# A change to a kernel

A Trainium2 kernel in Tile. Each change is traced through the code before it is run; then its result is given, and at the end why.

## The inputs

From the reference program:

~~~python
D_MODEL = 1024
BATCH = 1
SEQ = 256
DEPTH = 2
GRID_W = 64
CTX_LEN = 256
D_MIX = D_MODEL
HEAD_DIM = 64
POOL_GROUPS = 4
POOL_WINDOWS = (2, 4, 8, 16)
POOL_DIM = D_MIX // 4
POOL_GROUP_DIM = POOL_DIM // POOL_GROUPS
NA_HEADS = (D_MIX - POOL_DIM) // 2 // HEAD_DIM
NA_DIM = NA_HEADS * HEAD_DIM
NA_KH = 8
NA_KW = 16
RET_HEADS = (D_MIX - POOL_DIM - NA_DIM) // HEAD_DIM
RET_DIM = RET_HEADS * HEAD_DIM
RET_CHUNK = 128
D_FF = 2816
CONV_W = 3
ROPE_BASE = 10000.0
ROT_QUARTER = HEAD_DIM // 4
EPS = 1e-6
NEG_INF = -1e30
IN_SIZES = (POOL_DIM, NA_DIM, NA_DIM, NA_DIM, RET_DIM, RET_DIM, RET_DIM, RET_DIM)
IN_DIM = sum(IN_SIZES)
SPLIT_POINTS = tuple(int(s) for s in np.cumsum(IN_SIZES)[:-1])
GROUP_WIDTH = D_MODEL // 2
GROUP_HEADS = GROUP_WIDTH // HEAD_DIM
RW_HEADS = GROUP_HEADS
RW_DIM = GROUP_WIDTH
DECAY_LORA = 64
AAA_LORA = 64
GATE_LORA = 128
RW_GN_EPS = 64e-5
MLA_HEADS = GROUP_HEADS
MLA_NOPE = HEAD_DIM
MLA_ROPE = HEAD_DIM // 2
MLA_V = HEAD_DIM
TOP_K = 2
def setup_inputs(seed=0):
    out = dict(first_inputs(seed))
    for name, value in second_inputs(seed + 1).items():
        if name != "x":
            out[name + "_2"] = value
    return out
def setup_inputs(seed=0):
    import zlib
    import numpy as np
    out = dict(_drawn_inputs(seed))
    spreads = {}
    factors = {'na_rpb': 5.777, 'ret_gn_g': 3.933, 'mla_qnorm_0_2': 3.989, 'rw_lnx_b_0_2': 2.743}
    for name, (base, spread) in spreads.items():
        noise = np.random.default_rng([zlib.crc32(name.encode()), seed]).standard_normal(out[name].shape)
        drawn = base * np.exp(spread * noise) if base else spread * noise
        out[name] = __import__('jax').numpy.asarray(drawn.astype(out[name].dtype))
    for name, factor in factors.items():
        out[name] = (out[name] * factor).astype(out[name].dtype)
    return out
~~~

## The kernel

This version passes the check below. Parts that the changes do not touch are left out, as marked.

~~~python
from contextlib import ExitStack
import numpy as np
import concourse.bass as bass
import concourse.tile as tile
from concourse import mybir
from concourse._compat import with_exitstack
F32 = mybir.dt.float32
F32R = mybir.dt.float32r
AF = mybir.ActivationFunctionType
OP = mybir.AluOpType
AX = mybir.AxisListType
PSUM = bass.MemoryType.PSUM
P = 128
D = 1024
KT = 8
S = 256
DFF = 2816
# ... lines 18 to 23 stand in the diff
B0_AHEAD = {"removal": 30, "decays": 60}
VECS = (
    ("c", 8), ("c_ctx", 8), ("b_mod", 96), ("norm1_g", 16), ("pool_scale", 4), ("ret_gn_g", 6),
    ("norm2_g", 16), ("conv_w", 264), ("conv_b", 88), ("final_g", 8),
    ("norm_mix_0_2", 8), ("shift_mu_0_2", 14), ("rw_w0_0_2", 4), ("rw_a0_0_2", 4), ("rw_kk_0_2", 4),
    ("rw_ka_0_2", 4), ("rw_rk_0_2", 4), ("rw_lnx_g_0_2", 4), ("rw_lnx_b_0_2", 4), ("mla_qnorm_0_2", 2),
    ("mla_kvnorm_0_2", 1), ("norm_ffn_0_2", 8), ("norm_mix_1_2", 8), ("norm_ffn_1_2", 8), ("final_norm_2", 8),
)
VOFF = {}
_o = 0
for _n, _c in VECS:
    VOFF[_n] = _o
    _o += _c
NVEC = _o
def _const_parts():
# ... lines 39 to 41 left out
    out["ident"] = np.eye(P, dtype=f)
# ... lines 43 to 49 left out
    for g, w in enumerate((2, 4, 8, 16)):
# ... lines 51 to 67 left out
    pos = np.arange(S)
    ar = (pos // 64).astype(f)[None] * inv[:, None]
    ac = (pos % 64).astype(f)[None] * inv[:, None]
# ... lines 71 to 83 left out
    sel = np.zeros((P, 8), f)
    for g in range(4):
        sel[32 * g, 2 * g] = 1.0
        sel[32 * g + 2, 2 * g] = 1.0
        sel[32 * g + 1, 2 * g + 1] = 1.0
        sel[32 * g + 3, 2 * g + 1] = 1.0
    out["msel"] = sel
# ... lines 91 to 103 left out
    ang = pos.astype(f)[None] * (f(10000.0) ** (-np.arange(0, 32, 2, dtype=f) / f(32))).astype(f)[:, None]
    out["cosM"] = np.tile(np.cos(ang).astype(f), (8, 1))
    out["sinM"] = np.tile(np.sin(ang).astype(f), (8, 1))
    ang = pos.astype(f)[None] * (f(10000.0) ** (-np.arange(0, 64, 2, dtype=f) / f(64))).astype(f)[:, None]
# ... lines 108 to 118 left out
    out["iota"] = np.tile(np.arange(P, dtype=f), (P, 1))
# ... lines 120 to 125 left out
GROUPS = {
    "com": ("ident", "mean", "blk"),
# ... lines 128 to 130 left out
    "M": ("supper", "ones", "iota", "elow"),
# ... lines 132 to 134 left out
class Rwkv:
    def __init__(self, b, r, k, v, wa, gd, w2a2, g2):
        self.b, self.nc, self.mp = b, b.nc, b.mp
# ... lines 138 to 140 left out
    def X(self, tag):
        return self.b.mk(self.mp, [P, 4, P], F32, tag)
    def padded(self, dst, src, g, ts):
        for par in range(2):
            rows = slice(64 * par, 64 * par + 64)
            self.nc.gpsimd.tensor_copy(dst[rows, par::2], src[rows, 2 * g:2 * g + 2, ts])
    def mm(self, o, l, r):
        self.nc.tensor.matmul(o, l, r, start=True, stop=True)
    def each(self, fn):
        ps = self.b.smps()
# ... lines 151 to 153 left out
    def decays(self):
# ... lines 155 to 157 left out
        sg, a, cum, e0, em = [self.T4(t) for t in ("sg", "a", "cum", "e0", "em")]
        for j in range(4):
# ... lines 160 to 164 left out
            nc.vector.tensor_tensor_scan(cum[:, j], b.c("seg"), sg[:, j], 0.0, op0=OP.mult, op1=OP.add)
        c0 = float(np.exp(-0.5))
        e1 = sg
        nc.vector.tensor_tensor(flat(e1), flat(cum), flat(sg), op=OP.subtract)
        nc.scalar.activation(flat(e0), flat(cum), AF.Exp, scale=-c0)
        nc.scalar.activation(flat(em), flat(cum), AF.Exp, scale=c0)
        nc.scalar.activation(flat(e1), flat(e1), AF.Exp, scale=-c0)
        self.el = b.mk(self.mp, [P, 4, 4], F32, "el")
        nc.vector.tensor_copy(self.el, e0[:, :, 63::64])
        self.a, self.cum, self.e0, self.e1, self.em = a, cum, e0, e1, em
    def removal(self):
        nc, b = self.nc, self.b
        TT = nc.vector.tensor_tensor
        k = self.k
        kn = self.kn = self.T4("kn")
# ... lines 180 to 186 left out
    def keys(self):
        nc, b = self.nc, self.b
        TT = nc.vector.tensor_tensor
        k, a, kn = self.k, self.a, self.kn
# ... lines 191 to 197 left out
        TT(flat(bb), flat(kn), flat(a), op=OP.mult)
        TT(flat(bb), flat(bb), flat(self.em), op=OP.mult)
        TT(flat(kd), flat(kn), flat(self.e1), op=OP.mult)
        self.bb, self.kd = bb, kd
    def blocks(self):
        nc, b, mp = self.nc, self.b, self.mp
# ... lines 204 to 211 left out
        for tt in range(2):
# ... lines 213 to 228 left out
        nc, b, mp = self.nc, self.b, self.mp
        TT = nc.vector.tensor_tensor
# ... lines 231 to 249 left out
        TT = nc.vector.tensor_tensor
        r, k, v = self.r, self.k, self.v
        kb, bon = self.em, self.cum
        TT(flat(bon), flat(r), flat(k), op=OP.mult)
        TT(flat(kb), flat(k), flat(self.em), op=OP.mult)
        TT(flat(r), flat(r), flat(self.e0), op=OP.mult)
# ... lines 256 to 273 left out
    def group(self, g, yt):
        nc, b, mp = self.nc, self.b, self.mp
        TT = nc.vector.tensor_tensor
        mm, each = self.mm, self.each
# ... lines 278 to 281 left out
        X = lambda tag: self.X(tag + str(g))
# ... lines 283 to 286 left out
        for tt in range(2):
# ... lines 288 to 294 left out
                    nc.tensor.transpose(ps[:, i * P:i * P + P], src[:, 2 * g + i, ts], b.c("ident"))
# ... lines 296 to 343 left out
            for c in range(2):
                cs = slice(64 * c, 64 * c + 64)
                ch = 2 * tt + c
# ... lines 347 to 366 left out
                if ch < 3:
                    s3 = sp[:, :P].rearrange("p (j v) -> p j v", j=2)
                    if ch:
                        TT(sg_, s3, sg_, op=OP.add)
                        s3 = sg_
# ... lines 372 to 375 left out
    def finish(self, j, yt):
# ... lines 377 to 386 left out
class Build:
    def __init__(self, ctx, tc, I, taps=None, upto=None):
        self.ctx, self.tc, self.nc, self.I = ctx, tc, tc.nc, I
# ... lines 390 to 396 left out
        self.cs = {}
# ... lines 398 to 400 left out
    def mk(self, pool, shape, dt=F32, tag=None, bufs=None):
        self.n += 1
        kw = {} if bufs is None else {"bufs": bufs}
        return pool.tile(shape, dt, name=f"{tag}_{self.n}", tag=tag, **kw)
    def psum(self, bufs):
        self.px = ExitStack()
        self.psb = bufs
        self.ps = self.px.enter_context(self.tc.tile_pool(name=f"ps{bufs[0]}", bufs=1, space=PSUM, reuse_waits="tile"))
    def mmps(self):
        return self.mk(self.ps, [P, 512], F32, "mm", self.psb[0])
    def smps(self):
        return self.mk(self.ps, [P, 512], F32, "sm", self.psb[1])
    def t2k(self):
        return self.mk(self.wk, [P, 512], F32, "t2k", self.nt2k)
    def c(self, name):
        return self.cs[name]
# ... lines 417 to 426 left out
    def v(self, name, i, n=1):
        o = VOFF[name]
        return self.V[:, o + i:o + i + n]
# ... lines 430 to 435 left out
        nc.vector.tensor_tensor(dl, src, dh.bitcast(F32), op=OP.subtract)
    def load_w(self, src, kt, cols):
        units = []
        for k0, w3, kn in self.load_f(src, kt, cols):
            sub = self.sub
            nsub = -(-kn // (sub // cols))
            st = -(-kn // nsub)
            for s0 in range(0, kn, st):
                sn = min(st, kn - s0)
                wh = self.mk(self.wp, [P, sub], F32R, "wh", self.wbufs[1])
                wl = self.mk(self.wp, [P, sub], F32R, "wl", self.wbufs[1])
                r = lambda t: t[:, :sn * cols].rearrange("p (k c) -> p k c", k=sn)
                self.split(r(wh), r(wl), w3[:, s0:s0 + sn])
                units.append((k0 + s0, sn, r(wh), r(wl)))
        return units
    def load_f(self, src, kt, cols):
        step = min(kt, self.slot // cols)
        for k0 in range(0, kt, step):
            kn = min(step, kt - k0)
# ... lines 455 to 458 left out
    def mm3(self, out, lh, ll, rh, rl, first, last):
        nc = self.nc
        nc.tensor.matmul(out, lh, rh, start=first, stop=False)
        nc.tensor.matmul(out, lh, rl, start=False, stop=False)
        nc.tensor.matmul(out, ll, rh, start=False, stop=last)
    def fm(self, units, c0, act, t0, n, M=P):
        ah, al = act
        ps = self.mmps()
        ks = [(k0 + i, wh[:, i, c0:c0 + M], wl[:, i, c0:c0 + M]) for k0, kn, wh, wl in units for i in range(kn)]
        for i, (k, wh, wl) in enumerate(ks):
            self.mm3(ps[:M, :n], wh, wl, ah[:, k, t0:t0 + n], al[:, k, t0:t0 + n], i == 0, i == len(ks) - 1)
        return ps
    def side(self, ws, act, ns):
        ah, al = act
        ps = [self.mmps() for _ in ws]
        ks = [[(k0 + i, wh[:, i], wl[:, i]) for k0, kn, wh, wl in w for i in range(kn)] for w in ws]
        for i in range(len(ks[0])):
            for o, n, kw in zip(ps, ns, ks):
                k, wh, wl = kw[i]
                self.mm3(o[:, :n], wh, wl, ah[:, k, :n], al[:, k, :n], i == 0, i == len(kw) - 1)
        return ps
    def tm(self, units, c0, n, act, t0):
        ah, al = act
        ps = self.mmps()
        ks = [(k0 + i, wh[:, i, c0:c0 + n], wl[:, i, c0:c0 + n]) for k0, kn, wh, wl in units for i in range(kn)]
        for i, (k, wh, wl) in enumerate(ks):
            self.mm3(ps[:, :n], ah[:, k, t0:t0 + P], al[:, k, t0:t0 + P], wh, wl, i == 0, i == len(ks) - 1)
        return ps
    def rstd(self, src, kts, n, ones, eps, lead=None):
# ... lines 488 to 490 left out
        ps = self.smps()
# ... lines 492 to 516 left out
        ps, out = self.smps(), self.smps()
# ... lines 518 to 533 left out
            self.nc.tensor.matmul(out[:, t * P:t * P + P], cols[:, t:t + 1].to_broadcast([P, P]), self.c("ident"),
                                  start=True, stop=True)
    def first_rstd(self, h):
        nc = self.nc
        ps = self.smps()
# ... lines 539 to 543 left out
        nc.scalar.activation(r, ps, AF.Sqrt, bias=self.eps)
        nc.vector.reciprocal(r, r)
        return r
    def modnorm(self, h, act, streams, gs, sh, rs=None, first=None):
        nc = self.nc
        n = S * len(streams)
        rs = rs if rs is not None else self.rstd(h, KT, n, self.c("mean"), self.eps)
        ah, al = act
        for k in range(KT):
# ... lines 553 to 555 left out
            for i, s in enumerate(streams):
                sl = slice(i * S, i * S + S)
# ... lines 558 to 590 left out
    def mods(self, l, chunks, plain=()):
        nc = self.nc
        for g0 in range(0, len(chunks), 4):
# ... lines 594 to 596 left out
            for gi, ch in enumerate(grp):
                src = self.I["w_mod"][l, ch]
# ... lines 599 to 621 left out
        for ch in chunks:
# ... lines 623 to 643 left out
        for _ in range(n):
# ... lines 645 to 651 left out
        for _ in g:
# ... lines 653 to 697 left out
                nc.tensor.transpose(pt[:, k * P:k * P + P], pr[:, k * P:k * P + P], self.c("ident"))
# ... lines 699 to 709 left out
        nc, I = self.nc, self.I
# ... lines 711 to 745 left out
    def retention(self, l, hp, rq, rk, rv, gate, ns):
# ... lines 747 to 749 left out
        for par in range(2):
# ... lines 751 to 754 left out
            for s in range(ns):
                A = self.mk(self.wk, [P, 4, S], F32, "t4k", 3)
                vts = []
                for ks in ((0, 1) if s == 0 else (1,)):
                    ps = self.smps()
                    for kt in range(2):
                        k0 = ks * S + kt * P
# ... lines 762 to 777 left out
        ps = self.smps()
# ... lines 779 to 794 left out
    def neighborhood(self, l, hp, naq, nak, nav, out, ns):
        nc, I = self.nc, self.I
        raw = self.mk(self.wk, [P, 2, 2, 4, 64], F32, "t4k", 3)
        src = I["rpb"]
# ... lines 799 to 807 left out
        for par in range(2):
# ... lines 809 to 814 left out
            for s in range(ns):
                scs = []
                nk = 4 if s == 0 else 2
                for qt in range(2):
                    q0 = s * S + qt * P
                    ps = self.smps()
                    k0 = 0 if s == 0 else S
# ... lines 822 to 829 left out
    def layer_a(self, l):
        nc, tc, I = self.nc, self.tc, self.I
        ns = 2 if l == 0 else 1
        N = 2 * S
        NX = ns * S
# ... lines 835 to 840 left out
        rs = self.first_rstd(h) if l == 0 else self.rstd(h, KT, N, self.c("mean"), self.eps)
# ... lines 842 to 859 left out
        first = [self.load_w(wq[i], KT, P) for i in lead]
# ... lines 861 to 864 left out
        mp = mx.enter_context(tc.tile_pool(name=f"mix{l}", bufs=1, reuse_waits="tile"))
# ... lines 866 to 885 left out
        first = dict(zip(lead, self.side(first, act, [{0: NX, 6: NX, 12: NX}.get(i, N) for i in lead])))
        pairs = [qk[:2], qk[2:]]
        def pool():
            with tc.tile_pool(name=f"p{l}", bufs=1, reuse_waits="tile") as pp:
# ... lines 890 to 903 left out
        def keep(hp):
# ... lines 905 to 915 left out
            nc.scalar.activation(gate, feat(12 + hp, NX)[:, :NX], AF.Silu)
# ... lines 917 to 930 left out
        for ft in range(KT):
            w = self.load_w(I["w_out"][l, ft], KT, P)
# ... lines 933 to 936 left out
        first = [self.load_w(w_up[i], KT, P) for i in (0, NF, 1)]
        gs, sh = self.gains(l, 1, "norm2_g")
        self.modnorm(h, act, tuple(range(ns)), gs, sh)
        first = self.side(first, act, (NX,) * 3)
# ... lines 941 to 945 left out
        def up(i):
            ps = first.pop(0) if first else self.fm(self.load_w(w_up[i], KT, P), 0, act, 0, NX)
            return self.conv(l, ps, i, ns)
        for half in range(2):
            for f in range(HT):
                j = half * HT + f
                a = up(j)
                nc.scalar.activation(a[:, :NX], a[:, :NX], AF.Silu)
# ... lines 954 to 958 left out
            for ft in range(0, KT, 2):
                ws = [self.load_w(I["w_down"][l, ft + i][:, half * HT:(half + 1) * HT], HT, P) for i in range(2)]
                ps = self.side(ws, (gh, gl), (NX, NX)) if ft == 0 else (self.fm(w, 0, (gh, gl), 0, NX) for w in ws)
                for i, p in enumerate(ps):
# ... lines 963 to 965 left out
        rs = self.leave() if l else None
        ex.close()
        return rs
    def conv(self, l, ps, f, ns):
        nc = self.nc
        n = ns * S
        u = self.t2k()
        wv = lambda j: self.v("conv_w", (l * 3 + j) * 44 + f)
        nc.scalar.activation(u[:, :n], ps[:, :n], AF.Identity, bias=self.v("conv_b", l * 44 + f), scale=wv(1))
        u3 = u[:, :n].rearrange("p (s t) -> p s t", s=ns)
        p3 = ps[:, :n].rearrange("p (s t) -> p s t", s=ns)
        nc.vector.scalar_tensor_tensor(u3[:, :, 1:], p3[:, :, :S - 1], wv(0), u3[:, :, 1:], op0=OP.mult, op1=OP.add)
        nc.vector.scalar_tensor_tensor(u3[:, :, :S - 1], p3[:, :, 1:], wv(2), u3[:, :, :S - 1], op0=OP.mult, op1=OP.add)
        return u
    def residual(self, l, ft, ps, base, ns):
        for s in range(ns):
            sl = slice(s * S, s * S + S)
            self.nc.vector.scalar_tensor_tensor(self.h[:, ft, sl], ps[:, sl], self.mod[l][s][:, base + ft:base + ft + 1],
                                                self.h[:, ft, sl], op0=OP.mult, op1=OP.add)
    def weights(self, pool_ctx, name, bufs, slot=1536, sub=1536, side=None):
        self.slot, self.sub = slot, sub
        self.wp = pool_ctx.enter_context(self.tc.tile_pool(name=name, bufs=2, side=side, reuse_waits="tile"))
# ... lines 988 to 999 left out
        nc, I = self.nc, self.I
# ... lines 1001 to 1003 left out
    def block1(self):
        nc, I = self.nc, self.I
# ... lines 1006 to 1014 left out
        src = I["decays"]
        nc.gpsimd.dma_start(out=self.lg, in_=bass.AP(tensor=src.tensor, offset=src.offset, ap=[[0, P], [1, 24]]))
# ... lines 1017 to 1019 left out
        nc.vector.tensor_scalar(self.lgb, self.lg, float(S), None, op0=OP.mult)
        self.mods_setup()
        rs = self.layer_a(0)
        if self.upto != "a0":
            rs, enter = self.layer_a(1)
            return rs, enter, bx
        bx.close()
    def leave(self):
        nc = self.nc
        ps = self.smps()
        r = self.mk(self.wk, [P, 8], F32, "rs", 1)
        total = self.mk(self.wk, [P, 2 * S], F32, "ssq", 1)
        h = self.h
        for k in range(KT):
            sq = self.t2k()
            hk = self.h[:, k, :S]
            nc.scalar.activation(sq[:, :S], hk, AF.Square)
            nc.scalar.activation(sq[:, S:], hk, AF.Square, scale=self.v("final_g", k))
# ... lines 1038 to 1041 left out
            elif k < KT - 2:
                nc.gpsimd.tensor_tensor(total, total, sq, op=OP.add)
# ... lines 1044 to 1048 left out
        nc.scalar.activation(r1, ps[:, :2], AF.Sqrt, bias=self.eps)
        nc.vector.reciprocal(r1, r1)
        out = self.smps()
        self.spread(out, r1)
        nc.vector.tensor_tensor(r2, r1, r1, op=OP.mult)
        nc.vector.tensor_tensor(r2, r2, ps[:, 2:4], op=OP.mult)
        nc.scalar.activation(r2, r2, AF.Sqrt, bias=self.eps)
        nc.vector.reciprocal(r2, r2)
        self.spread(out[:, S:], r2)
        def enter(k):
            nc.vector.scalar_tensor_tensor(self.hb[:, k], h[:, k, :S], self.v("final_g", k), out[:, :S],
                                           op0=OP.mult, op1=OP.mult)
        return out[:, S:], enter
    def norm_into(self, dst, name, then=lambda k: None):
        rs = self.rstd(self.h, KT, S, self.c("mean"), self.eps, 0)
        for k in range(KT):
            self.nc.vector.scalar_tensor_tensor(dst[:, k, :S], self.h[:, k, :S], self.v(name, k), rs[:, :S],
                                                op0=OP.mult, op1=OP.mult)
            then(k)
    def attention(self, q, k, v, opart, ops, scale):
        nc = self.nc
        ps = self.smps()
        nc.tensor.matmul(ps[:, :P], q[:, :P], k[:, :P], start=True, stop=True)
        nc.tensor.matmul(ps[:, P:P + S], q[:, P:], k, start=True, stop=True)
        yield
        sc = self.t2k()
        nc.vector.scalar_tensor_tensor(sc[:, :3 * P], ps[:, :3 * P], scale, self.c("causal"), op0=OP.mult, op1=OP.add)
        PT = self.t2k()
        pr = self.t2k()
        for qt, (c0, c1) in enumerate(((0, P), (P, 3 * P))):
            nm = self.mk(self.wk, [P, 1], F32, "nm", 4)
            nc.vector.tensor_reduce(nm, sc[:, c0:c1], axis=AX.X, op=OP.max, negate=True)
            sm = self.mk(self.wk, [P, 1], F32, "sum", 4)
            nc.scalar.activation(pr[:, c0:c1], sc[:, c0:c1], AF.Exp, bias=nm, accum_out=sm)
            nc.vector.reciprocal(sm, sm)
            nc.vector.tensor_scalar(pr[:, c0:c1], pr[:, c0:c1], sm, None, op0=OP.mult)
        yield
        pt = self.smps()
        for c in range(0, 3 * P, P):
            nc.tensor.transpose(pt[:, c:c + P], pr[:, c:c + P], self.c("ident"))
        nc.scalar.copy(PT[:, :3 * P], pt[:, :3 * P])
        yield
        o = ops[opart:opart + 64]
        nc.tensor.matmul(o, v(0), PT[:, :S], start=True, stop=False, skip_group_check=True)
        nc.tensor.matmul(o[:, P:], v(1), PT[:, S:S + P], start=False, stop=True, skip_group_check=True)
    def layer_b0(self, rs=None, enter=None, leave=None):
        nc, tc, I = self.nc, self.tc, self.I
# ... lines 1096 to 1101 left out
        mkact = lambda: (self.mk(ap_, [P, KT, S], F32R, "ah"), self.mk(ap_, [P, KT, S], F32R, "al"))
        mx = ExitStack()
        act = mkact()
        first = [self.load_w(I["w_in_0_2"][i], KT, P) for i in B0_ORDER[:3]]
        self.modnorm(h, act, (0,), {0: self.v("norm_mix_0_2", 0, KT)}, None, rs, enter)
# ... lines 1107 to 1109 left out
        first = self.side(first, act, (S,) * 3)
        mp = self.mp = mx.enter_context(tc.tile_pool(name="mixb0", bufs=1, reuse_waits="tile"))
# ... lines 1112 to 1122 left out
        nc.vector.tensor_scalar(omu, self.v("shift_mu_0_2", 0, 14), -1.0, 1.0, op0=OP.mult, op1=OP.add)
# ... lines 1124 to 1131 left out
        for i in range(2):
            src = I["mla_wuq_0_2"][i * P:i * P + P].rearrange("p (h c) -> p h c", h=8)
            nc.gpsimd.dma_start(out=wqn[:, i], in_=src[:, :, :64])
            nc.gpsimd.dma_start(out=wqr[:, i], in_=src[:, :, 64:])
        wkv = self.mk(mp, [P, 8, P], F32, "wukv")
        nc.gpsimd.dma_start(out=wkv.rearrange("p h c -> p (h c)"), in_=I["mla_wukv_0_2"])
        def shifted(ps, ft, dst):
            nc.scalar.activation(dst, ps, AF.Copy, scale=omu[:, ft:ft + 1])
            nc.vector.scalar_tensor_tensor(dst[:, 1:], ps[:, :S - 1], self.v("shift_mu_0_2", ft), dst[:, 1:],
                                           op0=OP.mult, op1=OP.add)
        w_in = I["w_in_0_2"]
        def proj(*fts):
            for ft in fts:
                m = P if ft < 17 else 32
                if first:
                    ps = first.pop(0)[:, :S]
                else:
                    w = self.load_w(w_in[ft] if ft < 17 else I["w_kpe"], KT, m)
# ... lines 1150 to 1154 left out
                elif ft < 16:
                    nc.scalar.copy(ql[:, ft - 14], ps)
                elif ft == 16:
                    nc.scalar.copy(kvl[:, 0], ps)
                else:
                    nc.scalar.copy(kraw[:m], ps)
# ... lines 1161 to 1167 left out
        t1 = self.t2k()
        ps = self.mmps()
# ... lines 1170 to 1173 left out
        nc.vector.tensor_tensor(kpe, t1[:, :S], t1[:, S:], op=OP.add)
# ... lines 1175 to 1185 left out
        rs = self.rstd(h, KT, S, self.c("mean"), self.eps)
        ex.close()
        return rs
# ... lines 1189 to 1204 left out
    def out_proj(self, w_out, yt, k0):
        yt = [t[:, k0:k0 + 4] for t in yt]
        for c in range(0, KT, 2):
            w = self.load_w(w_out[c // 2][:, k0:k0 + 4], 4, 2 * P)
            for ft in (c, c + 1):
                ps = self.fm(w, (ft - c) * P, yt, 0, S)
                self.nc.vector.tensor_tensor(self.h[:, ft, :S], ps[:, :S], self.h[:, ft, :S], op=OP.add)
                yield
    def ffn_b(self, act):
        nc, tc, I = self.nc, self.tc, self.I
# ... lines 1215 to 1219 left out
        first = [self.load_w(w, KT, P) for w in (wg[0], wu[0], wg[1])]
        self.modnorm(self.h, act, (0,), {0: self.v("norm_ffn_0_2", 0, KT)}, None)
        first = self.side(first, act, (S,) * 3)
# ... lines 1223 to 1235 left out
    def rope(self, ps, swap, cos, sin, writes, scale=1.0):
# ... lines 1237 to 1243 left out
        for dst, rows in writes:
            nc.vector.tensor_tensor(dst, t1[rows, :S], t1[rows, S:], op=OP.add)
    def mla(self, wqn, wqr, wkv, ql, kvl, kpe, yt):
        nc, mp, I = self.nc, self.mp, self.I
        vv = self.mk(mp, [P, 2, 8, 64], F32, "w2a2")
        def norm(x, kts, mult, name):
# ... lines 1250 to 1259 left out
            rs = self.mmps()
# ... lines 1261 to 1265 left out
        for tt in range(2):
# ... lines 1267 to 1307 left out
    def layer_b1(self, rs):
        nc, tc, I = self.nc, self.tc, self.I
# ... lines 1310 to 1316 left out
        first = [self.load_w(wq[i], KT, P) for i in (0, 4, 1)]
        self.modnorm(h, act, (0,), {0: self.v("norm_mix_1_2", 0, KT)}, None, rs)
        first = self.side(first, act, (S,) * 3)
        mp = ex.enter_context(tc.tile_pool(name="mixb1", bufs=1, reuse_waits="tile"))
# ... lines 1321 to 1337 left out
        ps = self.fm(w, 0, act, 0, S, M=8)
# ... lines 1339 to 1344 left out
        nc.scalar.activation(ab, ab, AF.Exp, scale=-1.0)
        nc.scalar.activation(ab, ab, AF.Ln, bias=1.0)
        nc.vector.tensor_tensor(mn, mn, ab, op=OP.subtract)
        dc = self.mk(xp, [8, S], F32, "dc")
        nd = self.mk(xp, [8, S], F32, "nd")
        nc.vector.tensor_tensor_scan(dc, on, mn, 0.0, op0=OP.mult, op1=OP.add)
# ... lines 1351 to 1359 left out
        yt = (self.mk(ap_, [P, KT, S], F32R, "yh"), self.mk(ap_, [P, KT, S], F32R, "yl"))
# ... lines 1361 to 1365 left out
        def feat(i):
            ps = first.pop(0) if first else self.fm(self.load_w(wq[i], KT, P), 0, act, 0, S)
            step()
            return ps[:, :S]
        def tok(i, dst):
            w = self.load_w(I["w_v_1_2"][i], KT, 512)
            for tt in range(2):
                nc.scalar.copy(dst[:, tt], self.tm(w, 0, 512, act, tt * P))
                step()
                step()
        def pair(kt, q, k, v, scale):
            ops = self.smps()
            heads = [self.attention(q(par), k(par), lambda i, c=64 * (2 * (kt % 4) + par): v[:, i, c:c + 64], 64 * par,
                                    ops[:, :S], scale) for par in range(2)]
# ... lines 1380 to 1385 left out
        for hp in range(4):
            ps = feat(hp)
            for par in range(2):
                nc.scalar.activation(fq[half(par), 2 * hp + par], ps[half(par)], AF.Copy, scale=0.125)
            ps = feat(4 + hp)
            for par in range(2):
                nc.scalar.copy(fk[half(par), 2 * hp + par], ps[half(par)])
            if hp == 1:
                tok(0, fv)
            if hp:
                for i in ((0, 1) if hp == 1 else (hp,)):
                    live.append(pair(i, lambda par, i=i: fq[:, 2 * i + par], lambda par, i=i: fk[:, 2 * i + par], fv, 1.0))
        tok(1, mv)
        for hp in range(4):
# ... lines 1400 to 1402 left out
            self.rope(ps, "swap32", "cosF", "sinF", [(mkk[:, hp], slice(0, P))])
            live.append(pair(4 + hp, lambda par, hp=hp: mq[:, 2 * hp + par], lambda par, hp=hp: mkk[:, hp], mv, 0.125))
        live.append(self.out_proj(I["w_out_1_2"], yt, 0))
# ... lines 1406 to 1409 left out
        tg = self.mk(ap_, [P, KT, S], F32, "ah")
        sums = [self.smps() for _ in range(4)]
        total = self.mk(ap_, [P, S], F32, "al")
        def routing(k):
            sq = self.t2k()
            nc.scalar.activation(sq[:, :S], h[:, k, :S], AF.Square)
            nc.vector.tensor_scalar(tg[:, k], h[:, k, :S], self.v("norm_ffn_1_2", k), None, op0=OP.mult)
            for tt in range(2):
                sl = slice(tt * P, tt * P + P)
                nc.tensor.matmul(sums[2 + tt][:, :8], tg[:, k, sl], rw[:, k], start=k == 0, stop=k == KT - 1)
            if k < KT - 2:
                if k == KT - 3:
                    nc.scalar.activation(root, sq[:, :1], AF.Sqrt)
                if k:
                    nc.gpsimd.tensor_tensor(total, total, sq[:, :S], op=OP.add)
# ... lines 1425 to 1427 left out
            for src in (total, sq) if k == KT - 2 else (sq,):
                for tt in range(2):
                    nc.tensor.matmul(sums[tt][:, :1], src[:, tt * P:tt * P + P], self.c("mean")[:, :1],
                                     start=src is total, stop=k == KT - 1)
        for ft, _ in enumerate(self.out_proj(I["w_out_1_2"], yt, 4)):
# ... lines 1433 to 1436 left out
        for tt in range(2):
            for hf in range(2):
                ps = self.mmps()
                for k in range(4):
                    nc.tensor.transpose(ps[:, k * P:k * P + P], tg[:, 4 * hf + k, tt * P:tt * P + P], self.c("ident"))
                copies.append((tt, slice(512 * hf, 512 * hf + 512), ps))
        ex.close()
        return sums, copies
    def moe(self, sums, copies):
        nc, tc, I = self.nc, self.tc, self.I
        TT = nc.vector.tensor_tensor
# ... lines 1448 to 1450 left out
        mp = ex.enter_context(tc.tile_pool(name="moe", bufs=1, reuse_waits="tile"))
        self.nt2k = 3
        self.t2k()
        self.extra = (ex.enter_context(tc.tile_pool(name="wx", bufs=1, side="right", reuse_waits="tile")), 6)
        self.nload = self.wbufs[0]
        E = 8
        FE = 3584
        NC = FE // 512
        rx = ExitStack()
        rp = rx.enter_context(tc.tile_pool(name="rt", bufs=1, reuse_waits="tile"))
        th = self.mk(mp, [P, 2, D], F32R, "th")
        tl = self.mk(mp, [P, 2, D], F32R, "tl")
        sel = self.mk(mp, [P, 2, E], F32, "sel")
        pos = self.mk(mp, [P, 2, E], F32, "pos")
        comb = self.mk(mp, [P, 2, E, 2], F32R, "comb")
        idr = self.mk(mp, [P, P], F32R, "idr")
        nc.vector.tensor_copy(idr, self.c("ident"))
        rs = self.mk(rp, [P, 2], F32, "rst")
        lg = self.mk(rp, [P, 2, E], F32, "lgt")
        for tt in range(2):
            nc.scalar.activation(rs[:, tt:tt + 1], sums[tt][:, :1], AF.Sqrt, bias=self.eps)
        lr = self.mk(rp, [P, 2, E], F32, "lgr")
        for tt in range(2):
            nc.vector.tensor_copy(lr[:, tt], sums[2 + tt][:, :E])
        nc.vector.reciprocal(rs, rs)
        for tt, sl, ps in copies:
            nc.scalar.activation(th[:, tt, sl], ps, AF.Copy, scale=rs[:, tt:tt + 1])
        view = lambda t: t[:, :2 * E * E].rearrange("p (t a b) -> p t a b", t=2, a=E)
        gt, eq = view(self.t2k()), view(self.t2k())
        rk = self.mk(rp, [P, 2, E], F32, "rnk")
        a = lr[:, :, None, :].to_broadcast([P, 2, E, E])
        b = lr[:, :, :, None].to_broadcast([P, 2, E, E])
        TT(eq, a, b, op=OP.is_equal)
        TT(eq, eq, self.c("elow").rearrange("p (a b) -> p a b", a=E)[:, None].to_broadcast([P, 2, E, E]), op=OP.mult)
        TT(gt, a, b, op=OP.is_gt)
        TT(gt, gt, eq, op=OP.add)
        nc.vector.tensor_reduce(rk, gt, axis=AX.X, op=OP.add)
        nc.vector.tensor_scalar(sel, rk, 1.5, None, op0=OP.is_lt)
        ps = self.smps()
        nc.tensor.matmul(ps[:, :2 * E], self.c("supper"), sel, start=True, stop=False)
        nc.tensor.matmul(ps[:, E:2 * E], self.c("ones"), sel[:, 0], start=False, stop=True)
        cps = self.smps()
# ... lines 1493 to 1502 stand in the diff
        for tt, sl, pt in copies:
            nc.vector.scalar_tensor_tensor(tl[:, tt, sl], pt, rs[:, tt:tt + 1], th[:, tt, sl].bitcast(F32),
                                           op0=OP.mult, op1=OP.subtract)
        cnt = self.mk(mp, [P, 1], F32, "cnt")
        cnti = self.mk(mp, [P, 1], mybir.dt.int32, "cnti")
# ... lines 1508 to 1514 stand in the diff
                nm = self.mk(rp, [P, 1], F32, "rnm")
                nc.vector.tensor_reduce(nm, lg[:, tt], axis=AX.X, op=OP.max, negate=True)
                ex_ = self.mk(rp, [P, E], F32, "rex")
                sm = self.mk(rp, [P, 1], F32, "rsm")
                nc.scalar.activation(ex_, lg[:, tt], AF.Exp, bias=nm)
                TT(ex_, ex_, sel[:, tt], op=OP.mult)
                nc.vector.tensor_reduce(sm, ex_, axis=AX.X, op=OP.add)
                nc.vector.reciprocal(sm, sm)
                nc.vector.tensor_scalar(ex_, ex_, sm, None, op0=OP.mult)
# ... lines 1524 to 1540 stand in the diff
        gates()
        rx.close()
        nx = None
        prev = None
# ... lines 1545 to 1552 stand in the diff
                    if prev[1] == NC - 1:
                        self.combine(mp, prev[0], dn, G, comb, idr)
                prev = (e, ch, a)
            if e % 2:
# ... lines 1557 to 1563 stand in the diff
        finish()
# ... lines 1565 to 1585 stand in the diff
            dn = [self.mk(self.ps, [P, 512], F32, "dn", 2) for _ in range(2)]
        ah, al = a
        for k0, kn, wh, wl in self.load_w(self.I["moe_wd_1_2"][e, ch], 4, D):
            for i in range(kn):
# ... lines 1590 to 1636 stand in the diff
                G = self.mk(mp, [P, 2, P], F32, "eah", 2)
# ... lines 1638 to 1644 stand in the diff
                    for src in (th, tl):
                        for tt in range(2):
                            nc.tensor.matmul(ps[:, :P], src[:, tt, k * P:k * P + P].bitcast(F32), G[:, tt],
                                             start=i == 0, stop=i == 3)
                            i += 1
                    nc.scalar.copy(xg[:, k], ps[:, :P])
                dn = [self.mk(self.ps, [P, 512], F32, "dn", 2) for _ in range(2)]
                def wload(src, kn, cols):
                    t = self.mk(self.wp, [P, self.slot], F32, "wf", self.wbufs[0])
                    t3 = t[:, :kn * cols].rearrange("p (k c) -> p k c", k=kn)
                    nc.sync.dma_start(out=t3, in_=src)
                    return t3
# ... lines 1657 to 1663 stand in the diff
                                nc.tensor.matmul(ps, xg[:, k0 + i], w[:, i], start=k0 + i == 0, stop=k0 + i == KT - 1)
                        pg.append(ps)
                    s = self.t2k()
                    nc.scalar.activation(s, pg[0], AF.Silu)
                    TT(s, s, pg[1], op=OP.mult)
                    ps = self.smps()
                    for j in range(4):
                        nc.tensor.transpose(ps[:, j * P:j * P + P], s[:, j * P:j * P + P], self.c("ident"))
                    at = self.t2k()
                    nc.scalar.copy(at, ps)
                    for k0 in range(0, 4, 2):
                        w = wload(I["moe_wd_1_2"][bass.ds(e, 1), ch, :, k0:k0 + 2, :].rearrange("o p k c -> p (o k) c"), 2, D)
                        for i in range(2):
                            k = k0 + i
                            for hf in range(2):
                                nc.tensor.matmul(dn[hf], at[:, k * P:k * P + P], w[:, i, 512 * hf:512 * hf + 512],
                                                 start=ch == 0 and k == 0, stop=ch == 6 and k == 3)
                gt = self.mk(mp, [P, S], F32, "GT")
                ps = self.smps()
                for tt in range(2):
                    nc.tensor.matmul(ps[:, tt * P:tt * P + P], G[:, tt], self.c("ident"), start=True, stop=True)
                nc.scalar.copy(gt, ps[:, :S])
                ps = self.smps()
                for tt in range(2):
                    nc.tensor.matmul(ps[:, :1], G[:, tt], r[:, tt, 2:3], start=tt == 0, stop=tt == 1)
                cse = self.mk(self.wk, [P, 1], F32, "cse", 2)
                nc.scalar.copy(cse, ps[:, :1])
                y = self.mk(mp, [P, D], F32, "yh")
                for hf in range(2):
                    nc.scalar.activation(y[:, 512 * hf:512 * hf + 512], dn[hf], AF.Copy, scale=cse)
                for k in range(KT):
                    ps = self.smps()
                    nc.tensor.matmul(ps[:, :S], y[:, k * P:k * P + P], gt, start=True, stop=True)
                    TT(self.h[:, k], self.h[:, k], ps[:, :S], op=OP.add)
            finish()
    def block2(self, *entry):
        self.dp = self.ctx.enter_context(self.tc.tile_pool(name="dp", bufs=1, space=bass.MemoryType.DRAM))
        rs = self.layer_b0(*entry)
# ... lines 1702 to 1705 left out
        routed = self.layer_b1(rs)
# ... lines 1707 to 1726 left out
def host(inputs):
# ... lines 1728 to 1744 left out
    for n in ("moe_wg_1_2", "moe_wu_1_2"):
# ... lines 1746 to 1748 left out
    a["vecs"] = np.ascontiguousarray(np.concatenate([np.reshape(inputs[n], (-1, P)) for n, _ in VECS], 0).T)
# ... lines 1750 to 1762 left out
def kernel(**inputs):
# ... lines 1764 to 1767 left out
    I = {n: nc.dram_tensor(n, a.shape, mybir.dt.from_np(a.dtype), kind="ExternalInput").ap() for n, a in arrays.items()}
    I["out"] = nc.dram_tensor("out_0_dram", (D, S), F32, kind="ExternalOutput").ap()
# ... lines 1770 to 1773 left out
~~~

## The check

Each version is built for the chip and then run in the instruction-level simulator with its race detector on. The run must end, and the outputs must be finite and agree with the reference within bounds. A version can fail by a data race, a semaphore race, a deadlock, NaN or inf, wrong values, a read of memory that it has not written, or a refusal by the build. The simulator fills memory that was never written with NaN and refuses most reads of bytes that still belong to an earlier tile. Tile gives a tile its slot at its first write; tiles of one tag take their slots in the order in which the code first writes them, while other ready work may be reordered; a deadlock over slots is found when the kernel is built. The race detector takes semaphore waits and drains, with what follows from them, as order. Queue order serves between TensorE's matmuls and transposes, except in the row-tile case below; on another engine it does not order a compute instruction's write after an earlier compute instruction's read, whatever the distance. It also counts as data races, when nothing orders them, two engines on one PSUM bank and 32-partition quadrant, reads included; two matmuls from different row tiles of one tiling mode into one bank and quadrant; and two Pool instructions in which different Q7 cores both read or both write the same 16 partitions, the cores being counted from each operand's start partition. A wait on an engine's compute instruction covers its earlier compute instructions. Most reads of SBUF or PSUM bytes last written under another tensor's name are refused, padding included.

## Change 1, to the kernel above

~~~diff
--- before.py
+++ after.py
@@ -18,6 +18,7 @@
 NF = DFF // P
 NEG = -1e30
 MLA_STEPS = 1.4
+SLOTS = 96
 MODS_F32 = (1,3,5)
 B0_ORDER = (3, 4, 5, 6, 7, 12, "removal", 0, "decays", 13, 2, 8, 17, "keys", 10, 11, "blocks", 1, 9, 14, "inverses", 15, 16, "queries")
 A_ORDER = (("r0", "p", "n0", "r1", "n1", "n2", "r2"), ("n0", "n1", "r0", "r1", "n2", "r2", "p"))
@@ -1493,10 +1494,10 @@
         for tt in range(2):
             nc.tensor.matmul(cps[:, :E], self.c("ones"), sel[:, tt], start=tt == 0, stop=tt == 1)
         nc.vector.tensor_copy(pos, ps[:, :2 * E].rearrange("p (t e) -> p t e", t=2))
-        G = self.mk(mp, [P, 2, E, P], F32R, "G")
+        G = self.mk(mp, [P, 2, E, SLOTS], F32R, "G")
         def dispatch(e):
             for tt in range(2):
-                nc.vector.tensor_scalar(G[:, tt, e], self.c("iota"), pos[:, tt, e:e + 1], sel[:, tt, e:e + 1],
+                nc.vector.tensor_scalar(G[:, tt, e], self.c("iota")[:, :SLOTS], pos[:, tt, e:e + 1], sel[:, tt, e:e + 1],
                                         op0=OP.is_equal, op1=OP.mult)
         dispatch(0)
         dispatch(1)
@@ -1508,7 +1509,7 @@
         nc.vector.tensor_reduce(cnt, cps[:, :E], axis=AX.X, op=OP.max)
         nc.vector.tensor_copy(cnti, cnt)
         self.px.close()
-        self.psum((4, 2))
+        self.psum((2, 2))
         def gates():
             for tt in range(2):
                 nc.vector.tensor_scalar(lg[:, tt], lr[:, tt], rs[:, tt:tt + 1], None, op0=OP.mult)
@@ -1524,17 +1525,18 @@
                 nc.scalar.copy(comb[:, tt, :, 0], ex_)
                 TT(comb[:, tt, :, 1], ex_, comb[:, tt, :, 0].bitcast(F32), op=OP.subtract)
         def gather(e0):
-            xh = self.mk(mp, [P, KT, S], F32R, "xh")
-            xl = self.mk(mp, [P, KT, S], F32R, "xl")
+            x = self.mk(mp, [P, KT, 2, 2 * SLOTS], F32R, "xg", 2)
+            n = 2 * SLOTS
             for k in range(KT):
                 ps = self.smps()
                 for m, src in enumerate((th, tl)):
                     for tt in range(2):
-                        nc.tensor.matmul(ps[:, m * S:m * S + S], src[:, tt, k * P:k * P + P], G[:, tt, e0:e0 + 2],
+                        nc.tensor.matmul(ps[:, m * n:m * n + n], src[:, tt, k * P:k * P + P], G[:, tt, e0:e0 + 2],
                                          start=tt == 0, stop=tt == 1)
-                nc.scalar.copy(xh[:, k], ps[:, :S])
-                nc.vector.tensor_copy(xl[:, k], ps[:, S:])
-            return xh, xl
+                view = lambda m: ps[:, m * n:m * n + n].rearrange("p (e c) -> p e c", e=2)
+                nc.scalar.copy(x[:, k, :, :SLOTS], view(0))
+                nc.vector.tensor_copy(x[:, k, :, SLOTS:], view(1))
+            return x
         x = gather(0)
         for e in range(2, E):
             dispatch(e)
@@ -1545,8 +1547,8 @@
         dn = None
         for e in range(E):
             for ch in range(NC):
-                a = self.gate_up(mp, e, ch, x, (e % 2) * P)
-                if e % 2 and ch == NC - 1 and e + 1 < E:
+                a = self.gate_up(mp, e, ch, x[:, :, e % 2])
+                if e % 2 and ch == 3 and e + 1 < E:
                     nx = gather(e + 1)
                 if prev is not None:
                     dn = self.down(dn, *prev, NC)
@@ -1557,7 +1559,7 @@
                 x = nx
         dn = self.down(dn, *prev, NC)
         self.combine(mp, prev[0], dn, G, comb, idr)
-        of = self.mk(mp, [P, KT, S], F32, "xh")
+        of = self.mk(mp, [P, KT, S], F32, "xg", 2)
         out = I["out"].rearrange("(k p) t -> p k t", p=P)
         def finish():
             self.norm_into(of, "final_norm_2", lambda k: k % 2 and nc.sync.dma_start(out=out[:, k - 1:k + 1], in_=of[:, k - 1:k + 1]))
@@ -1565,21 +1567,36 @@
         self.overflow(mp, cnti, pos, sel, comb, th, tl, finish)
         ex.close()
         self.px.close()
-    def gate_up(self, mp, e, ch, x, c0):
+    def gate_up(self, mp, e, ch, x):
         nc, I = self.nc, self.I
         TT = nc.vector.tensor_tensor
-        pg = [self.tm(self.load_w(I[n][e, ch], KT, 512), 0, 512, x, c0) for n in ("moe_wg_1_2", "moe_wu_1_2")]
-        s = self.t2k()
-        nc.scalar.activation(s, pg[0], AF.Silu)
-        TT(s, s, pg[1], op=OP.mult)
-        ps = self.smps()
-        for j in range(4):
-            nc.tensor.transpose(ps[:, j * P:j * P + P], s[:, j * P:j * P + P], self.c("ident"))
-        ah = self.mk(mp, [P, 4, P], F32R, "eah", 2)
-        al = self.mk(mp, [P, 4, P], F32R, "eal", 2)
-        p3 = ps.rearrange("p (j t) -> p j t", j=4)
-        nc.scalar.copy(ah, p3)
-        TT(al, p3, ah.bitcast(F32), op=OP.subtract)
+        n = 2 * SLOTS
+        sums = []
+        for name in ("moe_wg_1_2", "moe_wu_1_2"):
+            pg = self.mk(self.ps, [P, 2, 512], F32, "mm", 2)
+            for k0, kn, wh, wl in self.load_w(I[name][e, ch], KT, 512):
+                for i in range(kn):
+                    k = k0 + i
+                    for j in range(4):
+                        o = pg[:, j // 2, j % 2 * n:j % 2 * n + n]
+                        f = slice(j * P, j * P + P)
+                        nc.tensor.matmul(o, wh[:, i, f], x[:, k], start=k == 0 and j % 2 == 0, stop=False,
+                                         skip_group_check=True)
+                        nc.tensor.matmul(o[:, :SLOTS], wl[:, i, f], x[:, k, :SLOTS], start=False, stop=k == KT - 1,
+                                         skip_group_check=True)
+            v = pg[:, :, :2 * n].rearrange("p b (j h c) -> p b j h c", j=2, h=2)
+            t = self.t2k()[:, :4 * SLOTS]
+            TT(t.rearrange("p (b j c) -> p b j c", b=2, j=2), v[:, :, :, 0], v[:, :, :, 1], op=OP.add)
+            if not sums:
+                nc.scalar.activation(t, t, AF.Silu)
+            sums.append(t)
+        s = sums[0]
+        TT(s, s, sums[1], op=OP.mult)
+        ah = self.mk(mp, [P, 4, SLOTS], F32R, "eah", 2)
+        al = self.mk(mp, [P, 4, SLOTS], F32R, "eal", 2)
+        s3 = s.rearrange("p (j t) -> p j t", j=4)
+        nc.scalar.copy(ah, s3)
+        TT(al, s3, ah.bitcast(F32), op=OP.subtract)
         return ah, al
     def down(self, dn, e, ch, a, NC):
         if ch == 0:
@@ -1590,47 +1607,52 @@
                 k = k0 + i
                 for hf in range(2):
                     sl = slice(512 * hf, 512 * hf + 512)
-                    self.mm3(dn[hf], ah[:, k], al[:, k], wh[:, i, sl], wl[:, i, sl],
+                    self.mm3(dn[hf][:SLOTS], ah[:, k], al[:, k], wh[:, i, sl], wl[:, i, sl],
                              ch == 0 and k == 0, ch == NC - 1 and k == 3)
         return dn
     def combine(self, mp, e, dn, G, comb, idr):
         nc = self.nc
         TT = nc.vector.tensor_tensor
+        C = SLOTS
         gt = self.mk(mp, [P, S], F32R, "GT")
         ps = self.smps()
         for tt in range(2):
-            nc.tensor.matmul(ps[:, tt * P:tt * P + P], G[:, tt, e], idr, start=True, stop=True)
-        nc.scalar.copy(gt, ps[:, :S])
+            nc.tensor.matmul(ps[:C, tt * P:tt * P + P], G[:, tt, e], idr, start=True, stop=True)
+        nc.scalar.copy(gt[:C], ps[:C, :S])
         ps = self.smps()
         for tt in range(2):
-            nc.tensor.matmul(ps[:, :2], G[:, tt, e], comb[:, tt, e], start=tt == 0, stop=tt == 1)
+            nc.tensor.matmul(ps[:C, :2], G[:, tt, e], comb[:, tt, e], start=tt == 0, stop=tt == 1)
         cs = self.mk(self.wk, [P, 1], F32, "cse", 2)
-        nc.vector.tensor_reduce(cs, ps[:, :2], axis=AX.X, op=OP.add)
+        nc.vector.tensor_reduce(cs[:C], ps[:C, :2], axis=AX.X, op=OP.add)
         yh = self.mk(mp, [P, D], F32R, "yh")
         yl = self.mk(mp, [P, D], F32R, "yl")
         for hf in range(2):
             sl = slice(512 * hf, 512 * hf + 512)
-            nc.scalar.activation(yh[:, sl], dn[hf], AF.Copy, scale=cs)
-            nc.vector.scalar_tensor_tensor(yl[:, sl], dn[hf], cs, yh[:, sl].bitcast(F32), op0=OP.mult, op1=OP.subtract)
+            nc.scalar.activation(yh[:C, sl], dn[hf][:C], AF.Copy, scale=cs[:C])
+            nc.vector.scalar_tensor_tensor(yl[:C, sl], dn[hf][:C], cs[:C], yh[:C, sl].bitcast(F32),
+                                           op0=OP.mult, op1=OP.subtract)
         for k in range(0, KT, 2):
             ps = self.smps()
             for i in range(2):
                 f = slice((k + i) * P, (k + i) * P + P)
-                nc.tensor.matmul(ps[:, i * S:i * S + S], yh[:, f], gt, start=True, stop=False)
-                nc.tensor.matmul(ps[:, i * S:i * S + S], yl[:, f], gt, start=False, stop=True)
+                nc.tensor.matmul(ps[:, i * S:i * S + S], yh[:C, f], gt[:C], start=True, stop=False)
+                nc.tensor.matmul(ps[:, i * S:i * S + S], yl[:C, f], gt[:C], start=False, stop=True)
             hv = self.h[:, k:k + 2].rearrange("p a b -> p (a b)")
             TT(hv, hv, ps, op=OP.add)
     def overflow(self, mp, cnti, pos, sel, comb, th, tl, finish):
+        n = self.nc.values_load(cnti[0:1, 0:1], min_val=0, max_val=S)
+        for first in range(SLOTS, S, P):
+            self.overflow_part(mp, n, first, pos, sel, comb, th, tl, finish)
+    def overflow_part(self, mp, n, first, pos, sel, comb, th, tl, finish):
         nc, tc, I = self.nc, self.tc, self.I
         TT = nc.vector.tensor_tensor
-        rec = self.mk(self.dp, [P, 2, 8, 3], F32, "rec")
+        rec = self.mk(self.dp, [P, 2, 8, 3], F32, f"rec{first}")
         rs = self.mk(mp, [P, 2, 8, 3], F32, "recs")
-        nc.vector.tensor_scalar(rs[:, :, :, 0], pos, float(-P), None, op0=OP.add)
+        nc.vector.tensor_scalar(rs[:, :, :, 0], pos, float(-first), None, op0=OP.add)
         nc.vector.tensor_copy(rs[:, :, :, 1], sel)
         TT(rs[:, :, :, 2], comb[:, :, :, 0].bitcast(F32), comb[:, :, :, 1].bitcast(F32), op=OP.add)
         nc.sync.dma_start(out=rec, in_=rs)
-        n = nc.values_load(cnti[0:1, 0:1], min_val=0, max_val=S)
-        with tc.If(n > P):
+        with tc.If(n > first):
             with tc.For_i(0, 8, 1) as e:
                 r = self.mk(mp, [P, 2, 3], F32, "ovr")
                 nc.sync.dma_start(out=r, in_=rec[:, :, bass.ds(e, 1), :].rearrange("p t o c -> p t (o c)"))
@@ -1638,7 +1660,7 @@
                 for tt in range(2):
                     nc.vector.tensor_scalar(G[:, tt], self.c("iota"), r[:, tt, 0:1], r[:, tt, 1:2],
                                             op0=OP.is_equal, op1=OP.mult)
-                xg = self.mk(mp, [P, KT, P], F32, "xl")
+                xg = self.mk(mp, [P, KT, P], F32, "xg", 2)
                 for k in range(KT):
                     ps = self.smps()
                     i = 0
@@ -1657,7 +1679,7 @@
                 for ch in range(7):
                     pg = []
                     for name in ("moe_wg_1_2", "moe_wu_1_2"):
-                        ps = self.mmps()
+                        ps = self.mk(self.ps, [P, 2, 512], F32, "mm", 2)[:, 0]
                         for k0 in range(0, KT, 4):
                             w = wload(I[name][bass.ds(e, 1), ch, :, k0:k0 + 4, :].rearrange("o p k c -> p (o k) c"), 4, 512)
                             for i in range(4):
~~~

### Trace

1. The diff, hunk by hunk.
 - `SLOTS = 96` is a new module constant.
 - `G` becomes `[P, 2, E, 96]` F32R. `dispatch` compares against `iota[:, :96]`.
 - `self.psum((4, 2))` becomes `(2, 2)`. Tag "mm" changes to 2 slots.
 - `gather` writes one tile `x` `[P, KT, 2, 192]`, tag "xg", 2 slots, in place of "xh"/"xl".
 - The expert loop passes `x[:, :, e % 2]`. `gather(e + 1)` moves to `ch == 3`.
 - `of` moves to tag "xg".
 - `gate_up` gets weights as stationary operand, a two-bank "mm" tile, an add of two column halves, SiLU, a product and a split. The transposes go.
 - `down` writes `dn[hf][:96]`. `combine` works on 96 partitions.
 - `overflow` loads `n` once and runs `overflow_part` for each `first`. The DRAM tag becomes `rec{first}`, and `xg` and the "mm" tile change.

2. PSUM banks after `self.psum((2, 2))`. "mm" is `[P, 2, 512]` F32, 4096 bytes, two banks, times 2 slots, so 4. "sm" has 2 and "dn" has 2. The total is 8 of 8. Overflow asks for `self.mk(self.ps, [P, 2, 512], F32, "mm", 2)[:, 0]`, the same tag and size, so nothing grows. Fits exactly.

3. `gather`. With n = 192, m = 0 writes columns 0:192 and m = 1 writes 192:384, inside one bank. The right operand `G[:, tt, e0:e0 + 2]` has 2 × 96 = 192 columns, which matches. Does the `start` of m = 1 destroy m = 0? It clears written bits and not data, and group 0 has already had both its matmuls. `view(0)` is `[P, 2, 96]`, going to `x[:, k, :, :96]`. `view(1)` goes to `x[:, k, :, 96:]`. Every byte of `x` is written. Closed.

4. Slots of "xg". gather(0) takes one. At e = 1, ch = 3, gather(2) takes the other while `x` of experts 0 and 1 is still read at ch 4 to 6. At e = 3, gather(4) needs the slot of gather(0), whose last read was e = 1, ch = 6. At e = 5, gather(6) needs the slot of gather(2), last read at e = 3, ch = 6. `of` then takes the slot of gather(4). Is there a cycle in the overflow? `of` stays live through both `finish` calls there, and the loop's `xg` takes the remaining slot, which is free after gather(6). Part two's `xg` can reuse that slot after part one, because slots come from a free pool. No cycle appears.

5. Space in `mp`. "xg" is 2 × 12288 = 24576 against 16384. "G" falls from 8192 to 6144. "eah" and "eal" fall from 8192 in all to 6144. The net growth is 4096 bytes per partition. The lines that size the other pools are left out, so the total cannot be formed.

6. Accumulation in `gate_up`. At k = 0, j = 0, `start` is true on bank 0, columns 0:192. `wl` then adds onto columns 0:96. At j = 1 `start` is false on columns 192:384; those bits were cleared by j = 0's start over the whole bank, so it overwrites. j = 2 starts bank 1 and j = 3 follows likewise. At k = 4 everything accumulates. At k = 7 the `wl` matmul carries stop. The Trainium skill gives `first_mm` on only the first matmul of the bank as a correct idiom for disjoint columns (PSUM page). Each output has 192 columns, within one bank. The high half gets wh·xh + wl·xh and the low half wh·xl. Their sum is the three-term product. The arithmetic is right as intended.

7. The new reduction of those halves: `v = pg[:, :, :2 * n].rearrange("p b (j h c) -> p b j h c", j=2, h=2)` has shape `[P, 2, 2, 2, 96]`. The instruction is `TT(t.rearrange(...), v[:, :, :, 0], v[:, :, :, 1], op=OP.add)`, with `TT = nc.vector.tensor_tensor`. The shapes agree: `[P, 2, 2, 96]` for both inputs and 384 elements for `t`. Where do the inputs live? `pg` comes from `self.ps`, opened with `space=PSUM`. Both `v[:, :, :, 0]` and `v[:, :, :, 1]` are views of `pg`, so this VectorE instruction has two tensor inputs in PSUM. Does any rule allow that? The Trainium skill's PSUM page says that a VectorE instruction may take at most one tensor input from PSUM, and that given two the chip reads the second as zeros. Neither exception (the MATCH_VALUE_LOAD pairs, pointer scalars) applies. The removed code had `TT(s, s, pg[1], op=OP.mult)` and `TT(al, p3, ah.bitcast(F32), ...)`, each with one PSUM operand. The new line is met at e = 0, ch = 0, for both weights, whatever the schedule. Operand memories are known when the instruction is built.

8. If the instruction were let through and obeyed as on the chip, the missing term would be wh·xl, the low part of the activations. That gives finite, slightly less precise results. NaN cannot come from it.

9. Rest of `gate_up`. `t2k()` has 3 slots; two are live in one call. `s3` is `[P, 4, 96]`, with hidden feature on partitions and slot on columns, as `down` needs for its stationary operand. `TT(s, s, sums[1])` reads SBUF twice, both from partition 0. Closed.

10. `down` and `combine`. `ah[:, k]` has 96 columns, so the outputs are `dn[hf][:96]`. `gt[:C]`, `cs[:C]`, `yh[:C]` and `yl[:C]` are written and read only on 96 partitions. The last matmuls contract over K = 96 from partition 0. Nothing unwritten is read.

11. Overflow. `range(96, 256, 128)` gives 96 and 224, covering positions 96 to 223 and 224 to 255 through the 128-wide `iota`. The two DRAM records have separate tags, and part two does not overwrite part one's. `n` is loaded before both `If` blocks. "recs" has one slot, and its rewrite waits for the DMA. `G` there is 1024 bytes in a 1536-byte "eah" slot. `xg` is 4096 bytes in 12288. No fault.

12. Weighing. Slots, banks, accumulation bits and partition ranges close. The certain fault is the add in `gate_up` with both tensor inputs in PSUM, an operand combination that the hardware rules do not allow, present in every chunk. It should be met first as a refusal when the kernel is built. Less likely is a silent run: either zeros for the second input and reduced precision, or a simulator that reads both and passes. The forecast is a refusal by the build.

Verdict before the run: the build refuses it (chance of passing: 25 in 100).

### Result

The version was refused by the build.

~~~text
AssertionError: tensor_tensor: in0 and in1 cannot both be in PSUM; an instruction reads at most one non-scalar input from PSUM (copy one to SBUF first)
  line 1737, in run: self.block2(*entry)
  line 1732, in block2: self.moe(*routed)
  line 1550, in moe: a = self.gate_up(mp, e, ch, x[:, :, e % 2])
  line 1589, in gate_up: TT(t.rearrange("p (b j c) -> p b j c", b=2, j=2), v[:, :, :, 0], v[:, :, :, 1], op=OP.add)
~~~

## Trying a fix

Step 7 found this fault: the refusal names in0 and in1 of the `TT` add in `gate_up`, which are `v[:, :, :, 0]` and `v[:, :, :, 1]`, both views of the PSUM tile `pg`. One half must reach SBUF first; `t` can hold it.

~~~diff
--- before.py
+++ after.py
@@ -1587,5 +1587,7 @@
             v = pg[:, :, :2 * n].rearrange("p b (j h c) -> p b j h c", j=2, h=2)
             t = self.t2k()[:, :4 * SLOTS]
-            TT(t.rearrange("p (b j c) -> p b j c", b=2, j=2), v[:, :, :, 0], v[:, :, :, 1], op=OP.add)
+            t4 = t.rearrange("p (b j c) -> p b j c", b=2, j=2)
+            nc.scalar.copy(t4, v[:, :, :, 1])
+            TT(t4, v[:, :, :, 0], t4, op=OP.add)
             if not sums:
                 nc.scalar.activation(t, t, AF.Silu)
~~~

The add then reads one input from PSUM and one from SBUF, and writes `t4` at the same addresses it reads. The copy and the add depend on each other through `t4`, so their reads of `pg` are ordered, and no tile is added. The remaining risk is what the refusal hid: the 4096 bytes of growth in `mp`, and two overflow parts under one loaded count. A pass is more likely than not. Chance of passing: 72 in 100.

The patched version was refused by the build.

~~~text
ValueError: Not enough space for pool "wx" with 48 kb per partition, max_allocated=0 in MemoryType.SB. There was 46.09375 kb per partition left
  Pool allocated at kernel.py:1455
  line 1795, in kernel: tile_two_blocks(tc, I)
~~~

### A second try, on top of the first

The first fault is gone and one that it hid now shows; step 5 left it open. Pool "wx" asks 48 kb per partition and finds 46.09375, so 1952 bytes are missing. Change 1 adds 4096 to `mp`: "xg" takes 2 × 12288 against 16384, while "G" gives back 2048, and "eah" with "eal" gives back 2048. `rp` opens after "wx"; its printed tiles likely need about 320 bytes more, so a repair must free roughly 2272. The overlap that two "xg" slots allow is the change's purpose, and the rule behind `self.extra` is left out. In `combine`, `yl` holds 4096 bytes, yet each step of the `k` loop reads only 256 of its columns. Made per step it holds 1024, which frees 3072. `yh` must stay whole, because the overflow writes `[P, D]` under its tag.

~~~diff
--- before.py
+++ after.py
@@ -1628,16 +1628,17 @@
         nc.vector.tensor_reduce(cs[:C], ps[:C, :2], axis=AX.X, op=OP.add)
         yh = self.mk(mp, [P, D], F32R, "yh")
-        yl = self.mk(mp, [P, D], F32R, "yl")
         for hf in range(2):
             sl = slice(512 * hf, 512 * hf + 512)
             nc.scalar.activation(yh[:C, sl], dn[hf][:C], AF.Copy, scale=cs[:C])
-            nc.vector.scalar_tensor_tensor(yl[:C, sl], dn[hf][:C], cs[:C], yh[:C, sl].bitcast(F32),
-                                           op0=OP.mult, op1=OP.subtract)
         for k in range(0, KT, 2):
+            c0 = k % 4 * P
+            yl = self.mk(mp, [P, 2 * P], F32R, "yl")
+            nc.vector.scalar_tensor_tensor(yl[:C], dn[k // 4][:C, c0:c0 + 2 * P], cs[:C],
+                                           yh[:C, k * P:k * P + 2 * P].bitcast(F32), op0=OP.mult, op1=OP.subtract)
             ps = self.smps()
             for i in range(2):
                 f = slice((k + i) * P, (k + i) * P + P)
                 nc.tensor.matmul(ps[:, i * S:i * S + S], yh[:C, f], gt[:C], start=True, stop=False)
-                nc.tensor.matmul(ps[:, i * S:i * S + S], yl[:C, f], gt[:C], start=False, stop=True)
+                nc.tensor.matmul(ps[:, i * S:i * S + S], yl[:C, i * P:i * P + P], gt[:C], start=False, stop=True)
             hv = self.h[:, k:k + 2].rearrange("p a b -> p (a b)")
             TT(hv, hv, ps, op=OP.add)
~~~

The space before "wx" should rise from 46.09375 to 49.09375 kb, which leaves 1120 bytes for the small tiles of `rp`. The values in `yl` are unchanged. Its one slot is rewritten after the two matmuls of the preceding step, which need nothing from later steps, so no cycle arises. `dn` is merely held longer. What remains is the overflow, whose two parts have not yet run, and any pool in left-out lines. Chance of passing: 76 in 100.

The patched version passed the check.

The run confirms both patches in the check; the patched version was not run on a chip. The copy cures the operand fault and the narrower `yl` frees the missing space, while two "xg" slots stay. Given up is some freedom in `combine`: each subtraction waits for the matmuls that read the previous `yl`, and `dn` is held longer. That `rp` needed its roughly 320 bytes beyond the 1952 was not tested alone.

## Why change 1 failed

Two rules decide the case. The first is the PSUM page of the Trainium skill: a VectorE instruction may take at most one tensor input from PSUM. The removed lines had one PSUM operand each, `pg[1]` and `p3`, so the old kernel never met that rule.

The second is space. The pools open at the same time must fit together in a partition, and a pool takes for each tag its number of slots times its largest tile. The first run stopped before this mattered, and the copy of one half only exposed it. In the kernel before the change `mp` was 4096 bytes smaller, which covered the 1952 that "wx" lacked.

On a chip. The build refuses this version, so no program exists and nothing reaches a chip.

The trace in hindsight. The forecast was right about the first refusal. Step 7 decided it: it traced both inputs to `pg` in the PSUM pool and applied the limit. Step 5 counted the net growth of 4096 bytes but could form no total, because the sizes of the other pools are left out; the first try's run showed that this growth did not fit. Step 12 named slots, banks, accumulation bits and partition ranges as closed and did not carry the open space total into its weighing, so its one certain fault was not the only one. The pass of the patched version agrees with steps 2, 4 and 6 on banks, on "xg" slots and on accumulation. The build's refusal settles the doubt in step 12 about a silent run: there is none.

To carry over. When an elementwise combination is moved directly onto matmul output, trace each tensor input of every new VectorE instruction to its pool; two views of one PSUM tile count as two PSUM inputs, and copying one to SBUF first, as the message puts it, is a cure. A growth in a pool whose total cannot be formed stays an open risk behind the first fault.
